# A change to a kernel

A Trainium2 kernel in Tile for eight cores. Each change is traced through the code before it is run; then its result is given, and at the end why.

## The inputs

From the reference program:

~~~python
D_MODEL = 1024
BATCH = 1
SEQ = 256
DEPTH = 2
N_MIXERS = 2
N_SUB = 3
EPS = 1e-6
HG_KDIM = 128
HG_HEADS = D_MODEL // HG_KDIM
HG_VDIM = D_MODEL // HG_HEADS
HG_F = HG_HEADS * HG_KDIM
HG_CHUNK = 64
GM_FFN = 6 * D_MODEL
GM_HALF = GM_FFN // 2
GM_GROUPS = 8
GM_GDIM = GM_HALF // GM_GROUPS
GM_CHUNK = 128
D_FF = ((8 * D_MODEL // 3 + 127) // 128) * 128
N_HGRN = (DEPTH + 1) // 2
N_GMLP = DEPTH // 2
kernel_name = "hybrid_hgrn2_gmlp_macaron_adaln"
_drawn_inputs = setup_float32
def setup_float32(seed: int = 0) -> dict:
    key = jax.random.key(0)
    ks = jax.random.split(key, 24)
    f32 = jnp.float32
    def nrm(k, shape, s):
        return s * jax.random.normal(k, shape, f32)
    return {
        "x": nrm(ks[0], (BATCH, SEQ, D_MODEL), 1.0),
        "c": nrm(ks[1], (BATCH, D_MODEL), 1.0),
        "ada_w": nrm(ks[2], (DEPTH, D_MODEL, 3 * N_SUB * D_MODEL), 0.5 * D_MODEL ** -0.5),
        "ada_b": nrm(ks[3], (DEPTH, 3 * N_SUB * D_MODEL), 0.02),
        "norm_pre": 1.0 + nrm(ks[4], (DEPTH, N_SUB, D_MODEL), 0.02),
        "norm_post": 1.0 + nrm(ks[5], (DEPTH, N_SUB, D_MODEL), 0.02),
        "ffn_w_in": nrm(ks[6], (DEPTH, 2, D_MODEL, 2 * D_FF), D_MODEL ** -0.5),
        "ffn_w_out": nrm(ks[7], (DEPTH, 2, D_FF, D_MODEL), D_FF ** -0.5),
        "hg_w_in": nrm(ks[8], (N_HGRN, D_MODEL, 2 * HG_F + 2 * D_MODEL), D_MODEL ** -0.5),
        "hg_w_out": nrm(ks[9], (N_HGRN, D_MODEL, D_MODEL), D_MODEL ** -0.5),
        "hg_out_norm": 1.0 + nrm(ks[10], (N_HGRN, HG_VDIM), 0.02),
        "hg_lb": nrm(ks[11], (DEPTH + 1, HG_F), 0.1),
        "gm_w_in": nrm(ks[12], (N_GMLP, D_MODEL, GM_FFN), D_MODEL ** -0.5),
        "gm_b_in": nrm(ks[13], (N_GMLP, GM_FFN), 0.02),
        "gm_ln_g": 1.0 + nrm(ks[14], (N_GMLP, GM_HALF), 0.02),
        "gm_ln_b": nrm(ks[15], (N_GMLP, GM_HALF), 0.02),
        "gm_w_s": nrm(ks[16], (N_GMLP, GM_GROUPS, GM_CHUNK, GM_CHUNK), GM_CHUNK ** -0.5),
        "gm_b_s": 1.0 + nrm(ks[17], (N_GMLP, GM_GROUPS, GM_CHUNK), 0.02),
        "gm_w_out": nrm(ks[18], (N_GMLP, GM_HALF, D_MODEL), GM_HALF ** -0.5),
    }
def setup_float32(seed=0):
    import zlib
    import numpy as np
    out = dict(_drawn_inputs(seed))
    spreads = {}
    factors = {'norm_pre': 4.254,
     'norm_post': 5.616,
     'hg_out_norm': 7.929,
     'hg_lb': 8.0,
     'gm_b_in': 8.0,
     'gm_ln_g': 8.0,
     'gm_ln_b': 8.0,
     'gm_b_s': 8.0}
    for name, (base, spread) in spreads.items():
        noise = np.random.default_rng([zlib.crc32(name.encode()), seed]).standard_normal(out[name].shape)
        drawn = base * np.exp(spread * noise) if base else spread * noise
        out[name] = __import__('jax').numpy.asarray(drawn.astype(out[name].dtype))
    for name, factor in factors.items():
        out[name] = (out[name] * factor).astype(out[name].dtype)
    return out
def setup_inputs():
    return {k: jnp.asarray(v).astype(jnp.bfloat16) for k, v in setup_float32(0).items()}
~~~

## The kernel

This version passes the check below.

~~~python
import ml_dtypes
import numpy as np
import concourse.bass as bass
from concourse import mybir
BF = mybir.dt.bfloat16
F32 = mybir.dt.float32
I32 = mybir.dt.int32
ACTF = mybir.ActivationFunctionType
OP = mybir.AluOpType
AX = mybir.AxisListType
ALL = ("core_a", "core_b", "hbm")
EPS = 1e-6
RSQRT_MAGIC = float(0x5F3759DF)
NCH = 8
FF = 352
KT = (128, 128, 96)
GC = 384
BIG = 2.0 ** 62
WINDOW = 3
FREE = 14
def input_shard_spec():
    return {
        "c": (None, ALL),
        "ada_w": (None, ALL, None),
        "ffn_w_out": (None, None, ALL, None),
        "hg_w_out": (None, ALL, None),
        "hg_lb": (None, ALL),
        "gm_ln_g": (None, ALL),
        "gm_ln_b": (None, ALL),
        "gm_w_s": (None, ALL, None, None),
        "gm_b_s": (None, ALL, None),
        "gm_w_out": (None, ALL, None),
    }
def _tables():
    n = 128
    t = np.arange(n)[None, :]
    s = np.arange(n)[:, None]
    G = np.zeros((n, 9, n), np.float32)
    M = np.zeros((n, 8, n), np.float32)
    for l in range(7):
        L = 2 << l
        same = (t // L) == (s // L)
        mid = (t // L) * L + L // 2
        right = t >= mid
        G[:, l] = np.where(right, (s >= mid) & (s <= t), (s > t) & (s < mid)) & same
        M[:, l] = same & right & (s < mid)
    G[:, 7] = s > t
    G[:, 8] = s <= t
    M[:, 7] = s == t
    ident = np.eye(n, dtype=np.float32)
    tri = (s <= t).astype(np.float32)
    stat = (t // 8 == s // 8) / 1024.0
    tab = np.concatenate([ident, tri, stat, G.reshape(n, -1), M.reshape(n, -1)], axis=1)
    return tab.astype(ml_dtypes.bfloat16)
def kernel(tc, ins, outs):
    nc = tc.nc
    x, out = ins["x"], outs[0]
    pid = nc.sync.partition_id()
    tab_d = nc.inline_tensor(_tables(), name="tables")
    E = mybir.EngineType
    pe, act, dve, pool, sp = nc.tensor, nc.scalar, nc.vector, nc.gpsimd, nc.sync
    with (
        tc.sbuf_pool(name="cst", bufs=1) as cp,
        tc.sbuf_pool(name="wts", bufs=1) as wp,
        tc.sbuf_pool(name="xch", bufs=1) as xp,
        tc.sbuf_pool(name="wk", bufs=2) as wk,
        tc.psum_pool(name="ps", bufs=1) as pp,
    ):
        a2a = [[xp.tile([128, 8, 128], BF, name=f"a2a{s}{h}") for h in range(2)] for s in range(6)]
        agb = [[xp.tile([128, 8, NCH, 16], BF, name=f"ag{s}{h}") for h in range(2)] for s in range(6)]
        modb = [xp.tile([128, 8, 24], F32, name=f"mod{i}") for i in range(6)]
        ag0 = [xp.tile([128, 8, NCH, 16], BF, name=f"agx{h}") for h in range(2)]
        lnst = [xp.tile([128, 8, 3], F32, name=f"lnst{h}") for h in range(2)]
        shared = [t[:] for p in a2a for t in p] + [t[:] for p in agb for t in p]
        shared += [t[:] for t in modb + ag0 + lnst]
        with (
            tc.collective(replica_groups=[list(range(8))], shared_outs=shared, sems=34) as cc,
            tc.manual_schedule(engines={E.PE, E.Activation, E.DVE, E.Pool, E.SP}),
        ):
            sems = list(cc.sems)
            last = [None]
            def mm(*a, **k):
                last[0] = pe.matmul(*a, **k)
            def tr(*a, **k):
                last[0] = pe.transpose(*a, **k)
            def send(dst, src, **pat):
                sem = sems.pop()
                inc = cc.remote_dma_broadcast_einops(dst, src, remote_sem=sem, **pat)
                cc.wait_inc(sem, inc, acquire=[dst])
            flow = []
            queue = []
            def bulk(dst, src):
                if lazy[0]:
                    queue.append((dst, src))
                    return
                d = sp.dma_start(out=dst, in_=src)
                if len(flow) >= WINDOW and len(flow) > FREE:
                    tc.add_manual_dep(d.ins, flow[-WINDOW].ins.name, mybir.DependencyInfo(
                        mybir.DependencyClass.Sync, mybir.DependencyReason.DATA), reason="load window")
                if gate[0] is not None:
                    tc.add_manual_dep(d.ins, gate[0].ins.name, mybir.DependencyInfo(
                        mybir.DependencyClass.Sync, mybir.DependencyReason.DATA), reason="queue order")
                    gate[0] = None
                flow.append(d)
            lazy = [False]
            gate = [None]
            def pump(n):
                for dst, src in queue[:n]:
                    d = sp.dma_start(out=dst, in_=src)
                    tc.add_manual_dep(d.ins, last[0].ins.name, mybir.DependencyInfo(
                        mybir.DependencyClass.Sync, mybir.DependencyReason.DATA), reason="load pace")
                del queue[:n]
            ada = {}
            def load_ada(i, eng=None):
                ada[i] = wp.tile([128, 3072], BF, name=f"ada{i}", tag="ada", bufs=3)
                src = ins["ada_w"][i // 3, :, (i % 3) * 3072:(i % 3 + 1) * 3072]
                if eng is not None:
                    eng.dma_start(out=ada[i][:], in_=src)
                else:
                    for k in range(4):
                        bulk(ada[i][:, k * 768:(k + 1) * 768], src[:, k * 768:(k + 1) * 768])
            load_ada(0, act)
            c_sb = cp.tile([128, 1], BF, name="c_sb")
            sp.dma_start(out=c_sb[:], in_=ins["c"][0].rearrange("(p o) -> p o", o=1))
            tab = cp.tile([128, 384 + 17 * 128], BF, name="tab")
            sp.dma_start(out=tab[:, 0:384], in_=tab_d[:, 0:384])
            xo = cp.tile([128, 2, 128], BF, name="xo")
            for h in range(2):
                sp.dma_start(out=xo[:, h, :], in_=x[0, bass.ds(pid * 16 + h * 128, 16), :].rearrange("t (c d) -> (t c) d", d=128))
            prm = cp.tile([96, 128], BF, name="prm")
            sp.dma_start(out=prm[0:48, :], in_=ins["norm_pre"].rearrange("l s (c d) -> (l s c) d", d=128))
            sp.dma_start(out=prm[48:96, :], in_=ins["norm_post"].rearrange("l s (c d) -> (l s c) d", d=128))
            adab = [cp.tile([72, 128], BF, name=f"adab{l}") for l in range(2)]
            sp.dma_start(out=adab[0][:], in_=ins["ada_b"][0].rearrange("(c d) -> c d", d=128))
            lbn = cp.tile([128, 3, 128], BF, name="lbn")
            sp.dma_start(out=lbn[:], in_=ins["hg_lb"].rearrange("(o a) b -> o a b", o=1).broadcast_to([128, 3, 128]))
            w_in = {}
            w_out = {}
            def load_ffn(i):
                l, j = i // 2, i % 2
                wi = wp.tile([128, NCH, 2, FF], BF, name=f"wi{i}", tag="wi", bufs=2)
                for q in range(4 if i == 0 else 0):
                    a, k = q // 2, q % 2 * 4
                    bulk(wi[:, k:k + 4, a, :], ins["ffn_w_in"][l, j, k * 128:(k + 4) * 128, a * 8 * FF:(a + 1) * 8 * FF]
                         .rearrange("(k p) e -> p k e", p=128)[:, :, bass.ds(pid * FF, FF)])
                for k in range(NCH if i > 0 else 0):
                    bulk(wi[:, k], ins["ffn_w_in"][l, j, k * 128:(k + 1) * 128, :]
                         .rearrange("p (a e) -> p a e", a=2)[:, :, bass.ds(pid * FF, FF)])
                w_in[i] = wi
                if i > 0:
                    load_out(i)
            def load_out(i):
                l, j = i // 2, i % 2
                wo = wp.tile([128, 3, 1024], BF, name=f"wo{i}", tag="wo", bufs=2)
                for k in range(3):
                    for q in range(2):
                        bulk(wo[0:KT[k], k, q * 512:(q + 1) * 512], ins["ffn_w_out"][l, j, k * 128:k * 128 + KT[k], q * 512:(q + 1) * 512])
                w_out[i] = wo
            load_ffn(0)
            ident = tab[:, 0:128]
            tri = tab[:, 128:256]
            Gt = tab[:, 384:384 + 9 * 128]
            Mt = tab[:, 384 + 9 * 128:384 + 17 * 128].rearrange("p (l t) -> p l t", t=128)
            onesV = cp.tile([128, 128], BF, name="onesV")
            dve.memset(onesV[:], 1.0 / 128)
            ones1 = cp.tile([128, 128], BF, name="ones1")
            dve.memset(ones1[:], 1.0)
            epsc = cp.tile([128, 1], F32, name="epsc")
            dve.memset(epsc[:], EPS)
            nhalf = cp.tile([128, 1], F32, name="nhalf")
            dve.memset(nhalf[:], -0.5)
            def act_tables(name):
                act.preload_act_table_set(name)
            SILU, LN_EXP, GELU = "silu_and_others", "natural_log_exp_and_others", "gelu_apprx_tanh_and_others"
            identf = cp.tile([128, 128], F32, name="identf")
            statf = cp.tile([128, 128], F32, name="statf")
            act_tables(LN_EXP)
            ce = cp.tile([128, 1], F32, name="ce")
            act.activation(ce[:], c_sb[:], ACTF.Exp, scale=-1.0)
            dve.tensor_scalar(ce[:], ce[:], 1.0, None, OP.add)
            dve.reciprocal(ce[:], ce[:])
            cond = cp.tile([128, 1], BF, name="cond")
            dve.tensor_tensor(cond[:], ce[:], c_sb[:], OP.mult)
            dve.tensor_copy(statf[:], tab[:, 256:384])
            dve.tensor_copy(identf[:], ident)
            def warm(dst, n):
                for _ in range(n):
                    mm(dst, ident, ident, start=True, stop=True)
            def idle(q, n):
                warm(pp.tile([128, 128], F32, name="ps_w", tag=f"y{q}")[:], n)
            def ada_mm(i):
                ps = pp.tile([128, 24], F32, name="ps_ada", tag="st")
                for j in range(24):
                    mm(ps[:, j:j + 1], ada[i][:, j * 128:(j + 1) * 128], cond[:], start=True, stop=True)
                sb = wk.tile([128, 24], F32, name="ada_sb")
                act.copy(sb[:], ps[:])
                send(modb[i][:], sb[:], repeat="R p f -> S p R f")
            def rows_to_cols(src, rows, name, tag="st"):
                ps = pp.tile([128, rows], BF, name="ps_rt", tag=tag)
                tr(ps[:], src, tab[0:rows, 0:rows])
                sb = cp.tile([128, rows], F32, name=name)
                dve.tensor_copy(sb[:], ps[:])
                return sb
            coefs = {}
            def mods_dve(i):
                eng = dve if i == 0 else pool
                red = wk.tile([128, 24], F32, name="mods_r")
                dve.tensor_reduce(red[:], modb[i][:].rearrange("p r j -> p j r"), AX.X, OP.add)
                m = cp.tile([128, 24], F32, name=f"mods{i}")
                eng.tensor_tensor(m[:], red[:], adabT[i // 3][:, (i % 3) * 24:(i % 3 + 1) * 24], OP.add)
                ac = wk.tile([128, 2, NCH], F32, name="ac")
                eng.tensor_scalar(m[:, 8:16], m[:, 8:16], 1.0, None, OP.add)
                eng.tensor_tensor(ac[:, 0, :], m[:, 8:16], prmT[:, i * 8:i * 8 + 8], OP.mult)
                eng.tensor_tensor(ac[:, 1, :], m[:, 16:24], prmT[:, 48 + i * 8:56 + i * 8], OP.mult)
                coefs[i] = [ac, m[:, 0:8]]
            def mods_bc(i):
                ac = coefs[i][0]
                acb = wk.tile([128, 2, 16, NCH], F32, name="acb", tag="acb", bufs=1)
                src = ac[:].unsqueeze(2).broadcast_to([128, 2, 16, NCH])
                if i == 1:
                    act.copy(acb[:], src)
                else:
                    pool.tensor_copy(acb[:], src)
                coefs[i].append(acb)
            def mods_pe(i):
                acb = coefs[i][2]
                ps = pp.tile([128, 2, 128], F32, name="ps_ac", tag="st")
                for j in range(2):
                    mm(ps[:, j, :], acb[:, j].rearrange("p t c -> p (t c)"), identf[:], start=True, stop=True)
                tb = wk.tile([128, 2, 128], F32, name="act")
                act.copy(tb[:], ps[:])
                coefs[i] = (tb[:, 0, :], coefs[i][1], tb[:, 1, :])
            def bc_ch(ap):
                return ap.unsqueeze(2).broadcast_to([128, NCH, 16])
            def row_sq(src, ss):
                jk = wk.tile([128, 128], BF, name="c_sq")
                act.activation(jk[:], src, ACTF.Square, accum_out=ss)
            def tok_mean(ss, n, name):
                ps = pp.tile([128, n], F32, name="ps_st", tag="st")
                mm(ps[:], statf[:], ss, start=True, stop=True)
                return ps
            def rsqrt(v, name):
                y = wk.tile([128, 1], F32, name=name)
                pool.tensor_tensor(y[:], v, nhalf[:], OP.pow)
                return y
            h_now = {}
            def publish(s, h, hb):
                buf = agb[s][h] if s >= 0 else ag0[h]
                send(buf[:], hb, repeat="R p c t -> S p R c t")
                h_now[h] = lambda ch: buf[:, :, ch, :]
            def contig(s, h, hc):
                dve.tensor_copy(hc[:].rearrange("p c (r t) -> p r c t", t=16), agb[s][h][:])
            adabT = [None, None]
            xres = [cp.tile([128, 128], F32, name=f"xres{h}") for h in range(2)]
            ss0 = [wk.tile([128, 1], F32, name="c_s0") for h in range(2)]
            for h in range(2):
                row_sq(xo[:, h, :], ss0[h][:])
            ada_mm(0)
            vsq = [[cp.tile([128, 1], F32, name=f"vsq{h}{q}") for q in range(2)] for h in range(2)]
            r0 = []
            for h in range(2):
                ps = pp.tile([128, 1], F32, name="ps_r0", tag=f"o{h}")
                mm(ps[:], statf[:], ss0[h][:], start=True, stop=True)
                dve.tensor_scalar(vsq[h][0][:], ps[:], EPS, None, OP.add)
                r0.append(rsqrt(vsq[h][0][:], "r0"))
            prmT = rows_to_cols(prm[:], 96, "prmT")
            adabT[0] = rows_to_cols(adab[0][:], 72, "adabT0")
            half = prmT[:, 48:96].rearrange("p (l s c) -> p l s c", l=2, s=3)
            for j in (0, 2):
                dve.tensor_scalar(half[:, :, j, :], half[:, :, j, :], 0.5, None, OP.mult)
            xr, pt0 = [], []
            for h in range(2):
                xr.append(wk.tile([128, 128], BF, name="c_hs"))
                act.activation(xr[h][:], xo[:, h, :], ACTF.Copy, scale=r0[h][:])
                pt0.append(pp.tile([128, 128], F32, name="ps_pt", tag=f"y{h}"))
                mm(pt0[h][:], xr[h][:], ident, start=True, stop=True)
            hg_keep = {}
            mods_dve(0)
            for h in range(2):
                pt = pt0[h][:].rearrange("p (t c) -> p c t", t=16)
                ha = wk.tile([128, NCH, 16], F32, name="c_xa")
                dve.tensor_tensor(ha[:], pt, bc_ch(coefs[0][0][:, 0, :]), OP.mult)
                hb = wk.tile([128, NCH, 16], BF, name="c_hb")
                gate[0] = dve.tensor_tensor(hb[:], ha[:], bc_ch(coefs[0][1]), OP.add)
                publish(-1, h, hb[:])
            load_out(0)
            sp.dma_start(out=adab[1][:], in_=ins["ada_b"][1].rearrange("(c d) -> c d", d=128))
            onm = cp.tile([128, 1], BF, name="onm")
            sp.dma_start(out=onm[:], in_=ins["hg_out_norm"][0].rearrange("(p o) -> p o", o=1))
            load_ada(1)
            hwi = wp.tile([128, NCH, 4, 128], BF, name="hwi")
            for k in range(NCH):
                bulk(hwi[:, k], ins["hg_w_in"][0, k * 128:(k + 1) * 128, :]
                     .rearrange("p (f e) -> p f e", f=4)[:, :, bass.ds(pid * 128, 128)])
            for q in range(2):
                n = 17 * 64
                bulk(tab[:, 384 + q * n:384 + (q + 1) * n], tab_d[:, 384 + q * n:384 + (q + 1) * n])
            hwo = wp.tile([128, 1024], BF, name="hwo")
            bulk(hwo[:], ins["hg_w_out"][0])
            gbu = cp.tile([3, 128], BF, name="gbu")
            sp.dma_start(out=gbu[:], in_=ins["gm_b_in"][0, bass.ds(pid * GC, GC)].rearrange("(a b) -> a b", b=128))
            gbv = cp.tile([1, GC], BF, name="gbv")
            sp.dma_start(out=gbv[:], in_=ins["gm_b_in"][:, bass.ds(pid * GC + 8 * GC, GC)])
            glg = cp.tile([128, GC], BF, name="glg")
            sp.dma_start(out=glg[:], in_=ins["gm_ln_g"].broadcast_to([128, GC]))
            glb = cp.tile([1, GC], BF, name="glb")
            sp.dma_start(out=glb[:], in_=ins["gm_ln_b"][:, :])
            gws = cp.tile([128, 128], BF, name="gws")
            sp.dma_start(out=gws[:], in_=ins["gm_w_s"][0, 0])
            gbs = cp.tile([1, 128], BF, name="gbs")
            sp.dma_start(out=gbs[:], in_=ins["gm_b_s"][0])
            lazy[0] = True
            load_ada(2)
            load_ffn(1)
            load_ada(3)
            load_ffn(2)
            load_ada(4)
            gwi = wp.tile([128, NCH, 2, GC], BF, name="gwi")
            for k in range(NCH):
                bulk(gwi[:, k], ins["gm_w_in"][0, k * 128:(k + 1) * 128, :]
                     .rearrange("p (a e) -> p a e", a=2)[:, :, bass.ds(pid * GC, GC)])
            gwo = wp.tile([128, 3, 1024], BF, name="gwo")
            for k in range(3):
                for q in range(2):
                    bulk(gwo[:, k, q * 512:(q + 1) * 512], ins["gm_w_out"][0, k * 128:(k + 1) * 128, q * 512:(q + 1) * 512])
            load_ada(5)
            load_ffn(3)
            lb_max = cp.tile([128, 128], F32, name="lb_mx")
            dve.tensor_tensor(lb_max[:], lbn[:, 0, :], lbn[:, 1, :], OP.max)
            dve.tensor_tensor(lb_max[:], lb_max[:], lbn[:, 2, :], OP.max)
            lb_e = cp.tile([128, 3, 128], F32, name="lb_e")
            dve.tensor_tensor(lb_e[:], lbn[:], lb_max[:].unsqueeze(1).broadcast_to([128, 3, 128]), OP.subtract)
            act.activation(lb_e[:], lb_e[:], ACTF.Exp)
            hg_keep["e"] = lb_e
            act_tables(SILU)
            mods_bc(0)
            for h in range(2):
                dve.tensor_copy(xres[h][:], xo[:, h, :])
            evac = [None]
            def emit_out(s, h, lhs, rhs, parts):
                po = [pp.tile([128, 4, 128], F32, name="ps_o", tag=f"o{b}") for b in range(2)]
                src = wk.tile([128, 8, 16, NCH], BF, name="a2a_src")
                n = len(parts)
                def unit(kt):
                    for b in range(2):
                        for d in range(4):
                            mm(po[b][:, d, :], lhs(kt, b * 4 + d), rhs(kt), start=(kt == 0 and d == 0), stop=(kt == n - 1 and d == 3), skip_group_check=True)
                        if kt < n - 1:
                            continue
                        o_v = po[b][:].rearrange("p c (s t) -> p s t c", t=16)
                        s_v = src[:, :, :, b * 4:b * 4 + 4]
                        if b == 0:
                            dve.tensor_copy(s_v, o_v)
                        else:
                            evac[0] = act.copy(s_v, o_v)
                    if kt == n - 1:
                        send(a2a[s][h][:], src[:].rearrange("p s t c -> p s (t c)"), rearrange="R p S f -> S p R f")
                return [lambda kt=kt: unit(kt) for kt in range(n)]
            def ffn_units(i, s, h):
                hid = [wk.tile([128, 128], BF, name=f"hid{j}") for j in range(3)]
                pab = [None] * 3
                def w_unit(j, ab):
                    n = KT[j]
                    if ab == 0:
                        pab[j] = pp.tile([128, 2, 128], F32, name="ps_ab", tag=f"ab{j}")
                    p = pab[j]
                    if j == 0 and ab == 0:
                        warm(p[:, 0, :], 26 if s == 0 and h == 0 else 4)
                    for k in range(NCH):
                        mm(p[0:n, ab, :], w_in[i][:, k, ab, j * 128:j * 128 + n], h_now[h](k), start=(k == 0), stop=(k == NCH - 1))
                def post(j):
                    n, p = KT[j], pab[j]
                    e = wk.tile([128, 128], F32, name="f_e")
                    act.activation(e[0:n, :], p[0:n, 0, :], ACTF.Silu)
                    dve.tensor_tensor(hid[j][0:n, :], e[0:n, :], p[0:n, 1, :], OP.mult)
                o = emit_out(s, h, lambda kt, ch: w_out[i][0:KT[kt], kt, ch * 128:(ch + 1) * 128],
                             lambda kt: hid[kt][0:KT[kt], :], KT)
                u = {f"{'ab'[ab]}{j}": (lambda j=j, ab=ab: w_unit(j, ab)) for j in range(3) for ab in range(2)}
                u.update({f"p{j}": (lambda j=j: post(j)) for j in range(3)})
                u.update({f"w{j}": o[j] for j in range(3)})
                return u
            def hg_setup_b():
                e = hg_keep["e"]
                sm = cp.tile([128, 128], F32, name="lb_s")
                dve.tensor_tensor(sm[:], e[:, 0, :], e[:, 1, :], OP.add)
                dve.tensor_tensor(sm[:], sm[:], e[:, 2, :], OP.add)
                dve.reciprocal(sm[:], sm[:])
                lb = cp.tile([128, 128], F32, name="lb_n")
                dve.tensor_tensor(lb[:], e[:, 0, :], sm[:], OP.mult)
                oml = cp.tile([128, 128], F32, name="oml_n")
                dve.tensor_scalar(oml[:], lb[:], -1.0, 1.0, OP.mult, OP.add)
                lbh = cp.tile([128, 128], BF, name="lb_h")
                dve.tensor_copy(lbh[:], oml[:])
                lbl = cp.tile([128, 128], BF, name="lb_l")
                dve.tensor_tensor(lbl[:], oml[:], lbh[:], OP.subtract)
                hg_keep["hl"] = (lb, lbh, lbl)
            def hg_setup_c():
                lb, lbh, lbl = hg_keep["hl"]
                ps = pp.tile([128, 128], F32, name="ps_lb", tag="st")
                mm(ps[:, 0:1], lbh[:], ident[:, 0:1], start=True, stop=False)
                mm(ps[:, 0:1], lbl[:], ident[:, 0:1], start=False, stop=True)
                omt = cp.tile([128, 1], F32, name="omt")
                dve.tensor_copy(omt[:], ps[:, 0:1])
                onf = cp.tile([128, 1], F32, name="onf")
                dve.tensor_copy(onf[:], onm[:])
                hg_keep["c"] = (lb, omt, onf)
                adabT[1] = rows_to_cols(adab[1][:], 72, "adabT1", "y1")
            def hg_units(s, h):
                lb, omt, onf = hg_keep["c"]
                t = {}
                hv = h_now[h]
                def u_hc():
                    t["hc"] = wk.tile([128, NCH, 128], BF, name="h_contig")
                    contig(s - 1, h, t["hc"])
                def u_nat():
                    pfi = pp.tile([128, 2, 128], F32, name="ps_fi", tag="ab0")
                    for k in range(NCH):
                        mm(pfi[:], t["hc"][:, k, :], hwi[:, k, 1:3, :], start=(k == 0), stop=(k == NCH - 1))
                    e = wk.tile([128, 128], F32, name="hg_e", tag="b6")
                    act.activation(e[:], pfi[:, 0, :], ACTF.Exp, scale=-1.0)
                    dve.tensor_scalar(e[:], e[:], BIG, None, OP.min)
                    r = wk.tile([128, 128], F32, name="hg_r", tag="b7")
                    dve.tensor_tensor(r[:], e[:], lb[:], OP.mult)
                    ln1 = wk.tile([128, 128], F32, name="hg_ln1", tag="f_e")
                    act.activation(ln1[:], e[:], ACTF.Ln, bias=1.0)
                    act.activation(r[:], r[:], ACTF.Ln, bias=1.0)
                    t.update(r=r, ln1=ln1, pfi=pfi)
                def u_nat2():
                    r, ln1, pfi = t["r"], t["ln1"], t["pfi"]
                    ln = wk.tile([128, 128], F32, name="hg_ln")
                    dve.tensor_tensor(ln[:], r[:], ln1[:], OP.subtract)
                    hi = wk.tile([128, 128], BF, name="hg_hi")
                    dve.tensor_copy(hi[:], ln[:])
                    lo = wk.tile([128, 128], BF, name="hg_lo")
                    dve.tensor_tensor(lo[:], ln[:], hi[:], OP.subtract)
                    t.update(hi=hi, lo=lo)
                def u_v():
                    v = cp.tile([128, 128], BF, name=f"hg_v{h}")
                    act.copy(v[:], t["pfi"][:, 1, :])
                    t["v"] = v
                def u_tr(j):
                    if j == 0:
                        t["pq"] = pp.tile([128, 3, 128], F32, name="ps_qfg", tag="ab1")
                        t["e3"] = wk.tile([128, 3, 128], F32, name="hg_e3", tag="b3")
                        warm(t["pq"][:, 0, :], 8 if h == 0 else 0)
                    pq = t["pq"]
                    col = (0, 1, 3)[j]
                    for k in range(NCH):
                        mm(pq[:, j, :], hwi[:, k, col, :], hv(k), start=(k == 0), stop=(k == NCH - 1))
                def u_ex():
                    pq, e = t["pq"], t["e3"]
                    act.activation(e[:, 0:3:2, :], pq[:, 0:3:2, :], ACTF.Exp, scale=-1.0)
                    act.activation(e[:, 1, :], pq[:, 1, :], ACTF.Exp)
                def u_r3(a, b):
                    e = t["e3"][:, a:b, :]
                    dve.tensor_scalar(e, e, BIG, None, OP.min)
                    if a == 0:
                        t["r3"] = wk.tile([128, 3, 128], F32, name="hg_r3", tag="b5")
                    r = t["r3"][:, a:b, :]
                    act.activation(r, e, ACTF.Ln, bias=1.0)
                    act.activation(r, r, ACTF.Exp, scale=-1.0)
                def u_arg():
                    pa = [pp.tile([128, 4, 128], F32, name="ps_arg", tag=f"o{b}") for b in range(2)]
                    for b in range(2):
                        for q, w in enumerate((t["hi"], t["lo"])):
                            if b == 0:
                                mm(pa[0][:], w[:], Gt[:, 0:512], start=(q == 0), stop=(q == 1))
                            else:
                                mm(pa[1][:, 0:3, :], w[:], Gt[:, 512:896], start=(q == 0), stop=False, skip_group_check=True)
                                mm(pa[1][:, 3, :], w[:], Gt[:, (7 + h) * 128:(8 + h) * 128], start=False, stop=(q == 1), skip_group_check=True)
                    t["pa"] = pa
                def u_E(b):
                    if b == 0:
                        t["E"] = wk.tile([128, 8, 128], BF, name="hg_E", tag="b0")
                    act.activation(t["E"][:, b * 4:b * 4 + 4, :], t["pa"][b][:], ACTF.Exp)
                def u_qkg():
                    r, pq = t["r3"], t["pq"]
                    kq = wk.tile([128, 2, 128], BF, name="hg_kq")
                    dve.tensor_scalar(kq[:, 0, :], r[:, 1, :], omt[:, 0:1], None, OP.mult)
                    dve.tensor_tensor(kq[:, 1, :], r[:, 0, :], pq[:, 0, :], OP.mult)
                    t.update(kq=kq, kT=kq[:, 0, :], qT=kq[:, 1, :])
                def u_g():
                    r, pq = t["r3"], t["pq"]
                    gT = wk.tile([128, 128], F32, name="hg_gT")
                    dve.scalar_tensor_tensor(gT[:], pq[:, 2, :], onf[:], r[:, 2, :], OP.mult, OP.mult)
                    t["gT"] = gT
                def u_x(b):
                    Ex = t["E"]
                    if b == 0:
                        t["x"] = wk.tile([128, 2, 8, 128], BF, name="hg_x", tag="b1")
                        t["kx"], t["qx"] = t["x"][:, 0], t["x"][:, 1]
                        if h == 0:
                            hg_keep["kx"], hg_keep["v"] = t["kx"], t["v"]
                    sl = slice(b * 4, b * 4 + 4)
                    dve.tensor_tensor(t["x"][:, :, sl, :], Ex[:, sl, :].unsqueeze(1).broadcast_to([128, 2, 4, 128]),
                                      t["kq"][:].unsqueeze(2).broadcast_to([128, 2, 4, 128]), OP.mult)
                def u_sc(b):
                    if b == 0:
                        t["P"] = wk.tile([128, 8, 128], BF, name="hg_P", tag="b2")
                    kx, qx = t["kx"], t["qx"]
                    psc = pp.tile([128, 4, 128], F32, name="ps_sc", tag=f"o{b}")
                    for j in range(4):
                        l = b * 4 + j
                        if l < 7:
                            mm(psc[:, j, :], kx[:, l, :], qx[:, l, :], start=True, stop=True)
                        else:
                            mm(psc[:, j, :], t["kT"], t["qT"], start=True, stop=True)
                    t[f"psc{b}"] = psc
                    if b == 1 and h == 1:
                        pcx = pp.tile([128, 128], F32, name="ps_cx", tag="ab2")
                        mm(pcx[:], hg_keep["kx"][:, 7, :], qx[:, 7, :], start=True, stop=True)
                        Px = wk.tile([128, 128], BF, name="hg_Px")
                        act.copy(Px[:], pcx[:])
                        t["Px"] = Px
                def u_P(b):
                    dve.tensor_tensor(t["P"][:, b * 4:b * 4 + 4, :], t[f"psc{b}"][:], Mt[:, b * 4:b * 4 + 4, :], OP.mult)
                def u_ho():
                    P = t["P"]
                    po = pp.tile([128, 128], F32, name="ps_ho", tag="ab2")
                    if h == 1:
                        mm(po[:], hg_keep["v"][:], t["Px"][:], start=True, stop=False)
                    for l in range(8):
                        mm(po[:], t["v"][:], P[:, l, :], start=(l == 0 and h == 0), stop=(l == 7))
                    osq = wk.tile([128, 128], BF, name="hg_osq")
                    act.activation(osq[:], po[:], ACTF.Square)
                    og = wk.tile([128, 128], F32, name="hg_og", tag="b7")
                    dve.tensor_tensor(og[:], t["gT"][:], po[:], OP.mult)
                    t.update(osq=osq, og=og)
                def u_hn():
                    osq, og = t["osq"], t["og"]
                    pst = pp.tile([128, 128], F32, name="ps_hst", tag="ab2")
                    mm(pst[:], onesV[:], osq[:], start=True, stop=True)
                    lr = wk.tile([128, 128], F32, name="hg_lr", tag="b6")
                    act.activation(lr[:], pst[:], ACTF.Ln, bias=epsc[:])
                    act.activation(lr[:], lr[:], ACTF.Exp, scale=-0.5)
                    oh = wk.tile([128, 128], BF, name="hg_oh")
                    dve.tensor_tensor(oh[:], og[:], lr[:], OP.mult)
                    t["oh"] = oh
                u = dict(hc=u_hc, nat=u_nat, nat2=u_nat2, v=u_v, ex=u_ex, r3=lambda: u_r3(0, 3), E0=lambda: u_E(0), E1=lambda: u_E(1), x0=lambda: u_x(0), x1=lambda: u_x(1), gt=u_g, q=lambda: u_tr(0), g=lambda: u_tr(2), f=lambda: u_tr(1), arg=u_arg, qkg=u_qkg,
                         P0=lambda: u_P(0), P1=lambda: u_P(1), sc0=lambda: u_sc(0), sc1=lambda: u_sc(1), ho=u_ho, hn=u_hn)
                (u["out"],) = emit_out(
                    s, h, lambda kt, ch: hwo[:, ch * 128:(ch + 1) * 128], lambda kt: t["oh"][:], (128,))
                return u
            gm = {}
            def gm_setup(i):
                if i == 0:
                    gm["bu"] = rows_to_cols(gbu[:], 3, "gm_bu", "y0")
                    ps = pp.tile([128, 128], BF, name="ps_wsT", tag="st")
                    tr(ps[:], gws[:], ident)
                    wsT = cp.tile([128, 128], BF, name="wsT")
                    dve.tensor_tensor(wsT[:], tri, ps[:], OP.mult)
                    gm["wsT"] = wsT
                    return
                ps2 = pp.tile([1, 128], F32, name="ps_wsum", tag="y1")
                mm(ps2[:], ones1[:, 0:1], gm["wsT"][:], start=True, stop=True)
                wsr = cp.tile([1, 128], F32, name="wsr")
                dve.tensor_copy(wsr[:], ps2[:])
                wsh = cp.tile([1, 128], BF, name="wsh")
                dve.tensor_copy(wsh[:], wsr[:])
                wsl = cp.tile([1, 128], BF, name="wsl")
                dve.tensor_tensor(wsl[:], wsr[:], wsh[:], OP.subtract)
                gm["rows"] = (wsh, wsl)
            def gm_units(s, h):
                t = {}
                hv = h_now[h]
                def u_hc():
                    t["hc"] = wk.tile([128, NCH, 128], BF, name="h_contig")
                    contig(s - 1, h, t["hc"])
                def u_v():
                    pv = pp.tile([128, GC], F32, name="ps_v", tag="ab0")
                    for k in range(NCH):
                        mm(pv[:], t["hc"][:, k, :], gwi[:, k, 1, :], start=(k == 0), stop=False)
                    mm(pv[:], ones1[0:1, :], gbv[:], start=False, stop=True)
                    t["pv"] = pv
                def u_vg():
                    pv = t["pv"]
                    vg = wk.tile([128, GC], BF, name="gm_vg", tag="b0")
                    act.activation(vg[:], pv[:], ACTF.Gelu_apprx_tanh)
                    st = wk.tile([128, 6], F32, name="gm_bn")
                    dve.bn_stats(st[:], vg[:])
                    mv = wk.tile([128, 2], F32, name="gm_mv")
                    dve.bn_aggr(mv[:], st[:])
                    tp = wk.tile([128, 3], F32, name="gm_tp")
                    dve.memset(tp[:, 0:1], float(GC))
                    dve.tensor_copy(tp[:, 1:2], mv[:, 0:1])
                    dve.tensor_scalar(tp[:, 2:3], mv[:, 1:2], float(GC), None, OP.mult)
                    send(lnst[h][:], tp[:], repeat="R p f -> S p R f")
                    t["vg"] = vg
                def u_u(j):
                    if j == 0:
                        t["pu"] = pp.tile([128, 3, 128], F32, name="ps_u", tag="ab1")
                        t["uT"] = wk.tile([128, 3, 128], BF, name="gm_uT", tag="b3")
                        if h == 0:
                            warm(t["pu"][:, 0, :], 8)
                    pu, uT = t["pu"], t["uT"]
                    for k in range(NCH):
                        mm(pu[:, j, :], gwi[:, k, 0, j * 128:(j + 1) * 128], hv(k), start=(k == 0), stop=(k == NCH - 1))
                def u_ug():
                    for j in range(3):
                        act.activation(t["uT"][:, j, :], t["pu"][:, j, :], ACTF.Gelu_apprx_tanh, bias=gm["bu"][:, j:j + 1])
                def u_b():
                    wsh, wsl = gm["rows"]
                    t["psp"] = pp.tile([128, 3, 128], F32, name="ps_sp", tag="ab2")
                    for j in range(3):
                        gl = glb[:, j * 128:(j + 1) * 128]
                        mm(t["psp"][:, j, :], gl, wsh[:], start=(j == 0), stop=False, skip_group_check=True)
                        mm(t["psp"][:, j, :], gl, wsl[:], start=False, stop=False, skip_group_check=True)
                        mm(t["psp"][:, j, :], ones1[0:1, :], gbs[:], start=False, stop=False, skip_group_check=True)
                def u_ln():
                    mv = wk.tile([128, 2], F32, name="gm_mv2")
                    dve.bn_aggr(mv[:], lnst[h][:].rearrange("p r f -> p (r f)"))
                    dve.tensor_scalar(mv[:, 1:2], mv[:, 1:2], EPS, None, OP.add)
                    rs = rsqrt(mv[:, 1:2], "gmr")[:]
                    t.update(mv=mv, rs=rs)
                def u_vh():
                    mv = t["mv"]
                    vh = wk.tile([128, GC], BF, name="gm_vh", tag="b5")
                    dve.scalar_tensor_tensor(vh[:], t["vg"][:], mv[:, 0:1], glg[:], OP.subtract, OP.mult)
                    t["vh"] = vh
                def u_wr():
                    wr = wk.tile([128, 128], BF, name="gm_wr")
                    dve.tensor_scalar(wr[:], gm["wsT"][:], t["rs"], None, OP.mult)
                    t["wr"] = wr
                def u_sp():
                    hid = [wk.tile([128, 128], BF, name=f"hid{j}") for j in range(3)]
                    for j in range(3):
                        mm(t["psp"][:, j, :], t["vh"][:, j * 128:(j + 1) * 128], t["wr"][:], start=False, stop=True, skip_group_check=True)
                    t["hid"] = hid
                def u_sh(j):
                        dve.tensor_tensor(t["hid"][j][:], t["uT"][:, j, :], t["psp"][:, j, :], OP.mult)
                u = dict(hc=u_hc, v=u_v, vg=u_vg, ug=u_ug, u0=lambda: u_u(0), u1=lambda: u_u(1), u2=lambda: u_u(2), b=u_b, ln=u_ln, vh=u_vh, wr=u_wr, sp=u_sp, sh0=lambda: u_sh(0), sh1=lambda: u_sh(1), sh2=lambda: u_sh(2))
                o = emit_out(s, h, lambda kt, ch: gwo[:, kt, ch * 128:(ch + 1) * 128], lambda kt: t["hid"][kt][:], (128,) * 3)
                u.update(o0=o[0], o1=o[1], o2=o[2])
                return u
            xb = [cp.tile([128, 128], BF, name=f"xb{h}") for h in range(2)]
            def chain_segs(s, h):
                t = {}
                C = coefs[s][2]
                v_old, v_new = vsq[h][s % 2], vsq[h][(s + 1) % 2]
                def c_y():
                    py = pp.tile([128, 128], F32, name="ps_y", tag=f"y{h}")
                    for r in range(8):
                        mm(py[:], a2a[s][h][:, r, :], ident, start=(r == 0), stop=(r == 7))
                    ss = wk.tile([128, 3], F32, name="c_ss")
                    row_sq(py[:], ss[:, 0:1])
                    t.update(ss=ss, py=py)
                def c_d():
                    ss, py = t["ss"], t["py"]
                    yc = wk.tile([128, 128], F32, name="c_yc")
                    dve.tensor_tensor(yc[:], C, py[:], OP.mult)
                    if s < 5:
                        jk = wk.tile([128, 128], F32, name="c_jk")
                        dve.tensor_tensor_reduce(jk[:], xres[h][:], yc[:], 2.0, 0.0, OP.mult, OP.add, ss[:, 1:2])
                        if (s, h) in ((0, 1), (1, 0)):
                            j2 = wk.tile([128, 128], F32, name="c_jk")
                            dve.tensor_tensor_reduce(j2[:], yc[:], yc[:], 1.0, 0.0, OP.mult, OP.add, ss[:, 2:3])
                        else:
                            row_sq(yc[:], ss[:, 2:3])
                    t["yc"] = yc
                def c_s():
                    ss = t["ss"]
                    ps = tok_mean(ss[:, 0:1], 1, "rp")
                    v = wk.tile([128, 1], F32, name="rpv")
                    dve.tensor_scalar(v[:], ps[:], EPS, None, OP.add)
                    t["r"] = rsqrt(v[:], "rp")
                    if s < 5:
                        q = wk.tile([128, 1], F32, name="c_q")
                        dve.reciprocal(q[:], v[:])
                        t["q"] = q
                def c_m():
                    r = t["r"][:]
                    if s == 5:
                        xb = wk.tile([128, 128], BF, name="c_xb")
                        evac[0] = dve.scalar_tensor_tensor(xb[:], t["yc"][:], r, xres[h][:], OP.mult, OP.add)
                        send(agb[s][h][:].rearrange("p r c t -> p r (c t)"), xb[:], repeat="R p f -> S p R f")
                        return
                    ps = tok_mean(t["ss"][:, 1:3], 2, "rq")
                    w = wk.tile([128, 1], F32, name="c_w")
                    dve.scalar_tensor_tensor(w[:], ps[:, 1:2], t["q"][:], v_old[:], OP.mult, OP.add)
                    dve.scalar_tensor_tensor(v_new[:], ps[:, 0:1], r, w[:], OP.mult, OP.add)
                    t["rq"] = rsqrt(v_new[:], "rq")
                def c_x():
                    dve.scalar_tensor_tensor(xres[h][:], t["yc"][:], t["r"][:], xres[h][:], OP.mult, OP.add)
                    xa = wk.tile([128, 128], F32, name="c_xa")
                    dve.tensor_tensor(xa[:], xres[h][:], coefs[s + 1][0], OP.mult)
                    t["xa"] = xa
                def c_h():
                    hs = wk.tile([128, 128], BF, name="c_hs")
                    dve.tensor_scalar(hs[:], t["xa"][:], t["rq"][:], None, OP.mult)
                    t["hs"] = hs
                def c_t():
                    pt = pp.tile([128, 128], F32, name="ps_pt", tag=f"y{h}")
                    mm(pt[:], t["hs"][:], ident, start=True, stop=True)
                    hb = wk.tile([128, NCH, 16], BF, name="c_hb")
                    dve.tensor_tensor(hb[:], pt[:].rearrange("p (t c) -> p c t", t=16), bc_ch(coefs[s + 1][1]), OP.add)
                    publish(s, h, hb[:])
                return dict(Y=c_y, D=c_d, S=c_s, M=c_m, W=c_x, H=c_h, T=c_t)
            def final(h):
                src = agb[5][h][:].rearrange("p r c t -> p r (c t)")
                dst = out[0, h * 128:(h + 1) * 128, :].rearrange("(r t) (c d) -> (t c) r d", t=16, d=128)
                d = sp.dma_start(out=dst, in_=src)
                if h == 0:
                    tc.add_manual_dep(d.ins, evac[0].ins.name, mybir.DependencyInfo(
                        mybir.DependencyClass.Sync, mybir.DependencyReason.DATA), reason="queue order")
            def run(order, *dicts, **fns):
                table = {}
                for d in dicts:
                    table.update(d)
                table.update(fns)
                for n in order.split():
                    if n.isdigit():
                        pump(int(n))
                    elif n[0] == "K":
                        idle(int(n[1]), int(n[2:]))
                    elif n in table:
                        table[n]()
            def pre(p, d):
                return {p + k: v for k, v in d.items()}
            def mods_fns(i):
                return dict(AD=lambda: ada_mm(i), MD=lambda: mods_dve(i), MB=lambda: mods_bc(i), MP=lambda: mods_pe(i))
            def ffn(i, s, c, orders, **fns):
                for h in range(2):
                    run(orders[h], ffn_units(i, s, h), c, fns)
                    c = chain_segs(s, h)
                return c
            PLAIN = ("a0 4 b0 p0 Y 3 a1 D S b1 M W H a2 b2 p1 p2 w0 T MD MB {0} w1 w2",
                     "MP a0 4 b0 p0 Y 3 a1 D S b1 M W H a2 b2 p1 p2 w0 T {1} w1 w2 AD")
            def plain(g0="", g1=""):
                return [o.format(g0, g1) for o in PLAIN]
            c = ffn(0, 0, {}, ("a0 a1 a2 LB b0 p0 b1 p1 b2 p2 LC MP0 w0 w1 w2 AD",
                               "a0 b0 p0 Y a1 D S MD MB b1 M MP W H a2 b2 p1 p2 w0 T w1 w2"),
                    MP0=lambda: mods_pe(0), LB=hg_setup_b, LC=hg_setup_c, **mods_fns(1))
            act_tables(LN_EXP)
            u = hg_units(1, 0)
            run("q hc nat 5 g f Y ex 5 nat2 r3 S arg K010 D M K028 E0 qkg E1 v x0 W x1 sc0 K016 H T P0 sc1 K010 P1 gt", u, c, mods_fns(2))
            w = hg_units(1, 1)
            run("5 2hc 1ho 2q 1hn 2nat 1out 2g 2f 2ex 2nat2 AD 2arg 4 2r3", pre("1", u), pre("2", w), mods_fns(2))
            c = chain_segs(1, 0)
            f0 = ffn_units(1, 2, 0)
            run("Y K108 MD 2E0 2qkg 2E1 D MB S K112 2x0 M MP 5 2v W H 2sc0 K110 2x1 T K108 2P0 2sc1 K106 2P1 2gt 2ho K112 2hn Fa0 Fb0 2out 4", pre("2", w), pre("F", f0), c, mods_fns(2))
            act_tables(SILU)
            c = chain_segs(1, 1)
            def both(i):
                f, g = mods_fns(i + 1), mods_fns(i + 2)
                return dict(f, AD=g["AD"])
            o = plain("G0", "G1")
            f = dict(G0=lambda: gm_setup(0), G1=lambda: gm_setup(1), A3=mods_fns(3)["AD"], **both(2))
            run("7 A3 a1 p0 b1 p1 Y 3 a2 D S b2 M p2 W H w0 w1 w2 T MD MB G0 K020", f0, c, f)
            c = chain_segs(2, 0)
            run(o[1], ffn_units(1, 2, 1), c, f)
            c = chain_segs(2, 1)
            c = ffn(2, 3, c, plain(), **both(3))
            act_tables(GELU)
            u = gm_units(4, 0)
            run("u0 4 hc v vg Y u1 S D 4 u2 ug ln vh M b K008 wr W sp K012 sh0 H sh1 T K004 sh2 MD MB", u, c, mods_fns(5))
            w = gm_units(4, 1)
            run("1o0 1o1 1o2 2u0 2hc MP 2v 4 2vg 2u1", pre("1", u), pre("2", w), mods_fns(5))
            c = chain_segs(4, 0)
            run("Y D S 2u2 2ug 2ln 2vh M 2b K114 2wr W 2sp K112 2sh0 H 2sh1 T K104 2sh2 2o0 2o1 2o2", pre("2", w), c, mods_fns(5))
            act_tables(SILU)
            c = chain_segs(4, 1)
            pump(99)
            c = ffn(3, 5, c, ("a0 b0 p0 Y a1 D S b1 M W H a2 b2 p1 p2 w0 T w1 w2", "a0 b0 p0 a1 b1 p1 a2 b2 p2 w0 w1 w2 Y D S K012 M"))
            run("Y D S M", c)
            final(0)
            final(1)
~~~

## The check

Each version is built for the chip and then run in the instruction-level simulator with its race detector on. The run must end, and the outputs must be finite and agree with the reference within bounds. A version can fail by a data race, a semaphore race, a deadlock, NaN or inf, wrong values, a read of memory that it has not written, or a refusal by the build. The simulator fills memory that was never written with NaN and refuses most reads of bytes that still belong to an earlier tile. Tile gives a tile its slot at its first write; tiles of one tag take their slots in the order in which the code first writes them, while other ready work may be reordered; a deadlock over slots is found when the kernel is built.

## Change 1, to the kernel above

~~~diff
--- before.py
+++ after.py
@@ -134,6 +134,7 @@
             sp.dma_start(out=adab[0][:], in_=ins["ada_b"][0].rearrange("(c d) -> c d", d=128))
             lbn = cp.tile([128, 3, 128], BF, name="lbn")
             sp.dma_start(out=lbn[:], in_=ins["hg_lb"].rearrange("(o a) b -> o a b", o=1).broadcast_to([128, 3, 128]))
+            held = []
             w_in = {}
             w_out = {}
             def load_ffn(i):
@@ -141,8 +142,8 @@
                 wi = wp.tile([128, NCH, 2, FF], BF, name=f"wi{i}", tag="wi", bufs=2)
                 for q in range(4 if i == 0 else 0):
                     a, k = q // 2, q % 2 * 4
-                    bulk(wi[:, k:k + 4, a, :], ins["ffn_w_in"][l, j, k * 128:(k + 4) * 128, a * 8 * FF:(a + 1) * 8 * FF]
-                         .rearrange("(k p) e -> p k e", p=128)[:, :, bass.ds(pid * FF, FF)])
+                    (held.append if q == 3 else lambda p: bulk(*p))((wi[:, k:k + 4, a, :], ins["ffn_w_in"][l, j, k * 128:(k + 4) * 128, a * 8 * FF:(a + 1) * 8 * FF]
+                         .rearrange("(k p) e -> p k e", p=128)[:, :, bass.ds(pid * FF, FF)]))
                 for k in range(NCH if i > 0 else 0):
                     bulk(wi[:, k], ins["ffn_w_in"][l, j, k * 128:(k + 1) * 128, :]
                          .rearrange("p (a e) -> p a e", a=2)[:, :, bass.ds(pid * FF, FF)])
@@ -224,7 +225,7 @@
                 coefs[i].append(acb)
             def mods_pe(i):
                 acb = coefs[i][2]
-                ps = pp.tile([128, 2, 128], F32, name="ps_ac", tag="st")
+                ps = pp.tile([128, 2, 128], F32, name="ps_ac", tag="y1" if i else "st")
                 for j in range(2):
                     mm(ps[:, j, :], acb[:, j].rearrange("p t c -> p (t c)"), identf[:], start=True, stop=True)
                 tb = wk.tile([128, 2, 128], F32, name="act")
@@ -283,6 +284,8 @@
                 hb = wk.tile([128, NCH, 16], BF, name="c_hb")
                 gate[0] = dve.tensor_tensor(hb[:], ha[:], bc_ch(coefs[0][1]), OP.add)
                 publish(-1, h, hb[:])
+                if h == 0:
+                    bulk(*held[0])
             load_out(0)
             sp.dma_start(out=adab[1][:], in_=ins["ada_b"][1].rearrange("(c d) -> c d", d=128))
             onm = cp.tile([128, 1], BF, name="onm")
@@ -296,7 +299,6 @@
                 n = 17 * 64
                 bulk(tab[:, 384 + q * n:384 + (q + 1) * n], tab_d[:, 384 + q * n:384 + (q + 1) * n])
             hwo = wp.tile([128, 1024], BF, name="hwo")
-            bulk(hwo[:], ins["hg_w_out"][0])
             gbu = cp.tile([3, 128], BF, name="gbu")
             sp.dma_start(out=gbu[:], in_=ins["gm_b_in"][0, bass.ds(pid * GC, GC)].rearrange("(a b) -> a b", b=128))
             gbv = cp.tile([1, GC], BF, name="gbv")
@@ -310,6 +312,7 @@
             gbs = cp.tile([1, 128], BF, name="gbs")
             sp.dma_start(out=gbs[:], in_=ins["gm_b_s"][0])
             lazy[0] = True
+            bulk(hwo[:], ins["hg_w_out"][0])
             load_ada(2)
             load_ffn(1)
             load_ada(3)
@@ -396,7 +399,7 @@
                 hg_keep["hl"] = (lb, lbh, lbl)
             def hg_setup_c():
                 lb, lbh, lbl = hg_keep["hl"]
-                ps = pp.tile([128, 128], F32, name="ps_lb", tag="st")
+                ps = pp.tile([128, 128], F32, name="ps_lb", tag="y0")
                 mm(ps[:, 0:1], lbh[:], ident[:, 0:1], start=True, stop=False)
                 mm(ps[:, 0:1], lbl[:], ident[:, 0:1], start=False, stop=True)
                 omt = cp.tile([128, 1], F32, name="omt")
@@ -727,17 +730,17 @@
                      "MP a0 4 b0 p0 Y 3 a1 D S b1 M W H a2 b2 p1 p2 w0 T {1} w1 w2 AD")
             def plain(g0="", g1=""):
                 return [o.format(g0, g1) for o in PLAIN]
-            c = ffn(0, 0, {}, ("a0 a1 a2 LB b0 p0 b1 p1 b2 p2 LC MP0 w0 w1 w2 AD",
-                               "a0 b0 p0 Y a1 D S MD MB b1 M MP W H a2 b2 p1 p2 w0 T w1 w2"),
+            c = ffn(0, 0, {}, ("a0 a1 a2 MP0 LB b0 p0 b1 p1 b2 p2 LC w0 w1 w2",
+                               "a0 AD b0 p0 Y a1 D S MD MB b1 M MP W H a2 b2 p1 p2 w0 T w1 w2"),
                     MP0=lambda: mods_pe(0), LB=hg_setup_b, LC=hg_setup_c, **mods_fns(1))
             act_tables(LN_EXP)
             u = hg_units(1, 0)
-            run("q hc nat 5 g f Y ex 5 nat2 r3 S arg K010 D M K028 E0 qkg E1 v x0 W x1 sc0 K016 H T P0 sc1 K010 P1 gt", u, c, mods_fns(2))
+            run("q hc nat 6 g f Y ex 5 nat2 r3 S arg K010 D M K028 E0 qkg E1 v x0 W x1 sc0 K016 H T P0 sc1 K010 P1 gt", u, c, mods_fns(2))
             w = hg_units(1, 1)
-            run("5 2hc 1ho 2q 1hn 2nat 1out 2g 2f 2ex 2nat2 AD 2arg 4 2r3", pre("1", u), pre("2", w), mods_fns(2))
+            run("7 2hc 1ho 2q 1hn 2nat 1out 2g 2f 2ex 2nat2 AD 2arg 4 2r3", pre("1", u), pre("2", w), mods_fns(2))
             c = chain_segs(1, 0)
             f0 = ffn_units(1, 2, 0)
-            run("Y K108 MD 2E0 2qkg 2E1 D MB S K112 2x0 M MP 5 2v W H 2sc0 K110 2x1 T K108 2P0 2sc1 K106 2P1 2gt 2ho K112 2hn Fa0 Fb0 2out 4", pre("2", w), pre("F", f0), c, mods_fns(2))
+            run("Y K108 MD 2E0 2qkg 2E1 D MB S K112 2x0 M MP 2v W H 2sc0 K110 2x1 T K108 2P0 2sc1 6 K106 2P1 2gt 2ho K112 2hn Fa0 Fb0 2out", pre("2", w), pre("F", f0), c, mods_fns(2))
             act_tables(SILU)
             c = chain_segs(1, 1)
             def both(i):
@@ -745,9 +748,9 @@
                 return dict(f, AD=g["AD"])
             o = plain("G0", "G1")
             f = dict(G0=lambda: gm_setup(0), G1=lambda: gm_setup(1), A3=mods_fns(3)["AD"], **both(2))
-            run("7 A3 a1 p0 b1 p1 Y 3 a2 D S b2 M p2 W H w0 w1 w2 T MD MB G0 K020", f0, c, f)
+            run("6 A3 a1 p0 b1 p1 Y 3 a2 D S b2 M p2 W H w0 w1 T w2 MD MB G0 K020", f0, c, f)
             c = chain_segs(2, 0)
-            run(o[1], ffn_units(1, 2, 1), c, f)
+            run(o[1].replace("a0 4", "a0 6"), ffn_units(1, 2, 1), c, f)
             c = chain_segs(2, 1)
             c = ffn(2, 3, c, plain(), **both(3))
             act_tables(GELU)
~~~

### Trace

1. Hunks in order.
 - `held = []` is a new host list.
 - `load_ffn(0)`: chunk q=3 (a=1, k=4, so `wi[:, 4:8, 1, :]`) goes to `held` instead of `bulk`.
 - `mods_pe`: `ps_ac` takes tag `y1` for i>0.
 - Publish loop: `bulk(*held[0])` after h=0's publish.
 - `hwo`: its load moves behind `lazy[0] = True`, to the head of the queue.
 - `hg_setup_c`: `ps_lb` moves from `st` to `y0`.
 - Orders: MP0 goes before LB, AD goes to the second half after a0, pump counts become 6/5, 7/4, 6, 6/3 and 6/3, and T goes ahead of w2 in one run.

2. Held chunk: does the call expression do what it says? The parenthesis holds `held.append if q == 3 else lambda p: bulk(*p)` and is called with one (dst, src) tuple. So q=0,1,2 reach `bulk` and q=3 is stored. Only i=0 runs this loop, hence `held` has length 1. At `bulk(*held[0])`, `lazy[0]` is still False, so a real DMA is issued. `len(flow)` is 3, not above FREE=14, so there is no window edge. `gate[0]` is the h=0 `hb` op, so the load waits for that DVE op and the gate is cleared; h=1 sets it again for `load_out(0)`.

3. Can that wait lock SP? `hb` of h=0 needs `xo`, `prm`, `adab[0]`, `tab[:, 0:384]` and `c_sb`, all issued earlier on SP, and `ada0`, issued on ACT. Nothing SP issues later feeds it. The first readers of `wi[:, 4:8, 1, :]` are b0, b1 and b2 of the first order, traced after the load, so the dependence is recorded. The chunk is written before it is read.

4. The queue must be recounted, since a consumer traced before its load would read unwritten bytes. Positions: hwo 1; ada2 2-5; wi1 6-13; wo1 14-19; ada3 20-23; wi2 24-31; wo2 32-37; ada4 38-41; gwi 42-49; gwo 50-55; ada5 56-59; wi3 60-67; wo3 68-73.

5. Cumulative pumps.
 - Run `u`: 6, then 11. Run `w`: 18, then 22.
 - Third run: the old 5 and 4 are gone and one 6 gives 28.
 - Next run: 34, then 37.
 - `o[1]`: the string contains "a0 4", so the replace takes effect: 43, then 46.
 - `ffn(2, 3)`: 50, 53, 57, 60.
 - gm: 64, 68, then 72; `pump(99)` takes the last one.

6. Consumers against those counts.
 - hwo (1) against `1out` in run `w`: count 18. Loaded.
 - ada2 (5) against AD in run `w`: 18.
 - wi1 (13) against Fa0: 28. wo1 (19) against w0: 34.
 - ada3 (23) against A3, right after the 6: 34.
 - ada4 (41) against AD at the end of `o[1]`: 46.
 - wi2 (31) and wo2 (37) against `ffn(2, 3)`: at least 46.
 - ada5 (59) against AD at the end of the second `ffn(2, 3)` order: 60, a margin of one.
 - gwi (49) and gwo (55) against gm: at least 60.
 - wi3 and wo3 against the last ffn: 73.
 Each load is traced ahead of its first reader.

7. Slots: can a pumped load wait on a release that lies behind it?
 - ada3 (from 20, run `w`) takes ada0's slot, freed in setup.
 - ada4 (from 38, `o[1]`) takes ada1's, whose reader AD has moved but only to the second order of the first ffn.
 - ada5 takes ada2's, freed in run `w`.
 - wi2 (from 24, third run) and wo2 take those of wi0 and wo0, last read in the first ffn.
 - wi3's first chunk (60) is pumped in the second `ffn(2, 3)` order, as before the change. It takes wi1's slot, last read in `ffn_units(1, 2, 1)`, one stage earlier.
 - wo3 (68) takes wo1's, also free.
 The pace edge names `last[0]`, a matmul already traced, so SP waits only backwards.

8. Does `ps_ac` on `y1` collide with the chain's `ps_y` or `ps_pt`? Walk every MP with i>0.
 - MP(1) runs beside `chain_segs(0, 0)`, which holds `y0`; the last `y1` tile was `adabT1`'s transpose in LC, copied out.
 - MP(2) runs beside `chain_segs(1, 0)`, between K112 and K110; both are `y1` warm tiles that nobody reads. K110 waits for MP's `act.copy`, and ACT waits on nothing later in PE order.
 - MP(3) opens `o[1]`, after T of chain (1,1), whose `ps_pt` the DVE `hb` op reads. G1's `y1` tile comes later.
 - MP(4) opens the second `ffn(2, 3)` order after T of chain (2,1).
 - MP(5) is in a run with no chain, after T of chain (3,1).
 No MP stands between an h=1 Y and its T. The tile is 1 KiB per partition, so one bank holds it.

9. `ps_lb` on `y0`: the previous `y0` tile is `pt0[0]`, read by `ha` of h=0 long before. The next is chain (0,0)'s `ps_y`. Its two matmuls are start then accumulate on one column, with only each other in the bank. The PSUM page of the Trainium skill says a `first_mm` clears bits over the whole bank, so the neighbour matters: LC puts no other matmul into that bank between the two.

10. MP0 earlier: it needs `coefs[0]` of length 3, which `mods_bc(0)` appended before the run. `st` was last used by `prmT` and `adabT0`, both copied out. `chain_segs(0, 0)` reads `coefs[0][2]` after the first order, when the tuple is in place. `acb` (bufs=1) is rewritten by MB of i=1 in the second order, after MP0's matmuls.

11. AD moved: `ada_mm(1)` writes `st` after a0 and `act.copy` drains it before S writes `st`. MD(1) reads `modb[1]` after the send, AD still being ahead of MD. The table has AD through `mods_fns(1)`; the first order no longer names it. Could the cores wait on each other? AD's send depends on `ada1`, `cond` and PE work up to a0, which needs the `modb[0]` sends, the first publishes and loads issued earlier. There is no circle.

12. Semaphores: sends are 6 mod + 2 + 12 a2a + 12 agb + 2 lnst = 34, equal to `sems=34`. Moving AD and T changes which index goes to which send, but identically on all cores, and each index still serves one send. The engine that holds the `wait_inc` is not in the printed lines.

13. T before w2: T of chain (1,1) needs `hs` from H, already traced. It sets `h_now[1]`, while the f0 units read `h_now[0]`, and w2 reads only `hid[2]` and `wo1`. p2 precedes w0, so `hid[2]` is there. `y1` is free after D has read `ps_y`.

14. Weighing: no buffer is read before its load and no slot wait points forward. The riskiest new access is the ada5 read with one pump to spare, closed by the second `ffn(2, 3)` order's "Y 3", which reaches 60 against 59. Next is b0's read of the held chunk, closed by `bulk(*held[0])` standing ahead of the ffn run. The forecast is a pass, with a small remainder for the unseen queue behaviour of the sends.

Verdict before the run: it passes the check (chance of passing: 90 in 100).

### Result

The version passed the check.

## Why change 1 passed

A near version read memory that it had not written, or went out of bounds:

~~~text
concourse.bass_interp.WorkerFailure: Worker process crashed during simulation: 1 (exit code 1), 2 (exit code 1), 3 (exit code 1), 4 (exit code 1), 5 (exit code 1), 6 (exit code 1), 7 (exit code 1), 8 (exit code 1)
Worker 1 raised RuntimeError: Attempt to read data for sbuf tensor ada5_328 (id: 101) accessed memory that's potentially conflicting with
- ada2_319 (line 115, id: 92)
(The other workers' errors are in this exception's `raised`, and on stderr.)
~~~

From that version to this one:

~~~diff
--- before.py
+++ after.py
@@ -749,7 +749,7 @@
             o = plain("G0", "G1")
             f = dict(G0=lambda: gm_setup(0), G1=lambda: gm_setup(1), A3=mods_fns(3)["AD"], **both(2))
-            run("5 A3 a1 p0 b1 p1 Y 3 a2 D S b2 M p2 W H w0 w1 T w2 MD MB G0 K020", f0, c, f)
+            run("6 A3 a1 p0 b1 p1 Y 3 a2 D S b2 M p2 W H w0 w1 T w2 MD MB G0 K020", f0, c, f)
             c = chain_segs(2, 0)
-            run(o[1], ffn_units(1, 2, 1), c, f)
+            run(o[1].replace("a0 4", "a0 6"), ffn_units(1, 2, 1), c, f)
             c = chain_segs(2, 1)
             c = ffn(2, 3, c, plain(), **both(3))
~~~

The place most likely to break was the read of `ada5` by `ada_mm(5)`, the `AD` that closes the second order of `ffn(2, 3, …)`. A queued load exists only once `pump` has issued it, so all four chunks must be pumped before that `AD`.

Putting `bulk(hwo[:], …)` after `lazy[0] = True` makes `hwo` entry 1 and places `ada5` at 56 to 59. The pumps now give 6+5, 7+4, 6, 6+3, 6+3, 4+3 and 4+3, which is 60 at that `AD`. The kernel before the change had `ada5` at 55 to 58 and 59 pumped, the same margin of one.

The near version has 5 where this one has `6 A3`, and lacks `.replace("a0 4", "a0 6")`: three pumps fewer, 57. Chunks 58 and 59, columns 1536 to 3071, were not yet issued when `AD` read them. With `bufs=3`, `ada5` takes the slot of `ada2`, and the message names exactly `ada5_328` against `ada2_319`. Matmuls 12 to 23 are the likely readers; the message does not give the instruction.

The rule that a read must not meet bytes of an earlier tile is the simulator's, shown by the message; the counts come from the code.

On a chip. No chip run of this version is shown, and a pass in the simulator leaves that open.

The trace in hindsight. The forecast was right. Steps 4 to 6 decided it: 73 queue entries, `ada5` ending at 59, 60 pumped, "a margin of one".

Step 6, "wo1 (19) against w0: 34": `w0` stands after the `3`, so the count is 37; still enough. Step 12, "Moving AD and T changes which index": moving `AD` does not, since its send still follows directly that of `a2a[0][0]`; only `T` before `w2` swaps two sends. Step 3 leaves out of the needs of `hb` the `modb[0]` sends of all eight cores; those rest on `ada0` and `c_sb`, issued earlier on each core, so its conclusion holds.

Step 12 left open which engine holds `wait_inc`. It holds none: it only declares the coming count, and later accesses to the acquired buffer wait for it. The pass also settles, for the simulator, the moved PSUM tags in steps 8 and 9.

To carry over. When a load is added to a hand-pumped queue or pump counts are changed, recount each later tile's last queue position against the total pumped before its first reader. A reader traced ahead of its load can meet the bytes of an earlier tile, or memory never written.
